# A change to a kernel

A Trainium2 kernel in raw Bass. Each change is traced through the code before it is run; then its result is given, and at the end why.

## The inputs

From the reference program:

~~~python
D_MODEL = 1024
BATCH = 1
SEQ = 2048
DEPTH = 1
DEC_BATCH = 1
DEC_SEQ = 64
PAST_LEN = 128
CHUNK = 64
CONV_CH = 512
CONV_WIDTH = 31
N_HEADS = 8
HEAD_DIM = 64
ATTN_W = N_HEADS * HEAD_DIM
MIX_W = CONV_CH + ATTN_W
IN_COLS = 2 * CONV_CH + 3 * ATTN_W
D_FF = 4 * D_MODEL
Q_BLOCK = 128
EPS = 1e-6
kernel_name = "hymba_conformer_stickbreaking_stream_step"
_drawn_inputs = setup_inputs
def setup_inputs(seed: int = 0) -> dict:
    key = jax.random.key(seed)
    ks = jax.random.split(key, 20)
    f32 = jnp.float32
    def nrm(k, shape, scale):
        return jax.random.normal(k, shape, f32) * scale
    return {
        "x_prompt": nrm(ks[0], (BATCH, SEQ, D_MODEL), 1.0),
        "x_sample": nrm(ks[1], (DEC_BATCH, DEC_SEQ, D_MODEL), 1.0),
        "cache_k": nrm(ks[2], (DEPTH, DEC_BATCH, PAST_LEN, N_HEADS, HEAD_DIM), 1.0),
        "cache_v": nrm(ks[3], (DEPTH, DEC_BATCH, PAST_LEN, N_HEADS, HEAD_DIM), 1.0),
        "state_conv": nrm(ks[4], (DEPTH, DEC_BATCH, CONV_WIDTH - 1, CONV_CH), 0.5),
        "g_mix": 1.0 + nrm(ks[5], (DEPTH, D_MODEL), 0.02),
        "w_in": nrm(ks[6], (DEPTH, D_MODEL, IN_COLS), D_MODEL ** -0.5),
        "w_dw": nrm(ks[7], (DEPTH, CONV_WIDTH, CONV_CH), CONV_WIDTH ** -0.5),
        "b_dw": nrm(ks[8], (DEPTH, CONV_CH), 0.02),
        "g_cn": 1.0 + nrm(ks[9], (DEPTH, CONV_CH), 0.02),
        "b_cn": nrm(ks[10], (DEPTH, CONV_CH), 0.02),
        "w_pw": nrm(ks[11], (DEPTH, CONV_CH, CONV_CH), CONV_CH ** -0.5),
        "g_q": 1.0 + nrm(ks[12], (DEPTH, HEAD_DIM), 0.02),
        "g_k": 1.0 + nrm(ks[13], (DEPTH, HEAD_DIM), 0.02),
        "w_out": nrm(ks[14], (DEPTH, MIX_W, D_MODEL), MIX_W ** -0.5),
        "g_ff": 1.0 + nrm(ks[15], (DEPTH, D_MODEL), 0.02),
        "w_ff1": nrm(ks[16], (DEPTH, D_MODEL, D_FF), D_MODEL ** -0.5),
        "w_ff2": nrm(ks[17], (DEPTH, D_FF, D_MODEL), D_FF ** -0.5),
    }
def setup_inputs(seed=0):
    import zlib
    import numpy as np
    out = dict(_drawn_inputs(seed))
    spreads = {}
    factors = {'b_dw': 3.84, 'g_cn': 6.157, 'b_cn': 6.816, 'g_q': 37.504, 'g_k': 7.89, 'g_ff': 3.448}
    for name, (base, spread) in spreads.items():
        noise = np.random.default_rng([zlib.crc32(name.encode()), seed]).standard_normal(out[name].shape)
        drawn = base * np.exp(spread * noise) if base else spread * noise
        out[name] = __import__('jax').numpy.asarray(drawn.astype(out[name].dtype))
    for name, factor in factors.items():
        out[name] = (out[name] * factor).astype(out[name].dtype)
    return out
~~~

## The kernel

This version passes the check below. Parts that the changes do not touch are left out, as marked.

~~~python
import concourse.bass as bass
from concourse import mybir
from collections import namedtuple
from contextlib import ExitStack
F32 = mybir.dt.float32
F32R = mybir.dt.float32r
ALU = mybir.AluOpType
ACT = mybir.ActivationFunctionType
AX = mybir.AxisListType
P = 128
D = 1024
KD = D // P
SEQ, DEC, PAST = 2048, 64, 128
NH, HD = 8, 64
AW = NH * HD
CC, CW = 512, 31
CB = CC // P
# ... lines 18 to 20 left out
BANK = 512
CHUNK = 512
NC = SEQ // CHUNK
TMAX = CHUNK + DEC
# ... lines 25 to 27 left out
SMP = CHUNK + HIST
CVW = SMP + DEC
NO_LIMIT, EXCLUDED = 3e38, -1e4
KIB = 1024
NEVER = 10 ** 9
def tiles(c):
    t = [(P * i, P) for i in range(CHUNK // P)]
    return t + [(CHUNK, DEC)] if c == NC - 1 else t
def splits(c):
# ... lines 37 to 43 stand in the diff
    for c in range(NC):
        for kind in range(2 if c == NC - 1 else 1):
            seq = []
            for head in range(NH):
                for p in range(1 if kind else 2):
                    for s in range(0 if kind else c, -1, -1):
                        rows = [(0, DEC)] if kind else [(P * i, P) for i in (2 * p, 2 * p + 1)]
                        for t, (q0, r) in enumerate(rows):
# ... lines 52 to 62 stand in the diff
ATT = attention()
def passes(c):
    return [ATT[c, kind] for kind in range(2 if c == NC - 1 else 1)]
def att_steps_total(c):
    return sum(len(seq) + TAIL for seq in passes(c))
def att_piece(c, step, delay):
    for seq in passes(c):
        if step < len(seq) + TAIL:
            k = step - delay
            return seq[k] if 0 <= k < len(seq) else None
        step -= len(seq) + TAIL
    return None
def att_end(c, what):
    q = passes(c)[-1][-1]
    return {"z": q.z, "v": q.v, "o": q.o, "m": q.m}[what] + 1
# ... lines 78 to 122 left out
    for n, (kind, c, j) in enumerate(W):
# ... lines 124 to 129 left out
def ticks():
    at, t = {}, 0.0
# ... lines 132 to 151 left out
    kind, c, j = W[n]
    nt = len(tiles(c))
# ... lines 154 to 156 left out
    if kind in "kvq":
# ... lines 158 to 173 left out
def build(nc, x_prompt, x_sample, cache_k, cache_v, state_conv, g_mix, w_in, w_dw, b_dw, g_cn, b_cn, w_pw,
# ... lines 175 to 177 left out
    with ctx:
# ... lines 179 to 242 left out
        a_v = place("a_v", [P, SEQ // P, P], F32R, o_a + 8 * KIB)
# ... lines 244 to 246 left out
        aT_lo = place("aT_lo", [P, 2, 4, 2 * P], F32R, o_a + 30 * KIB)
# ... lines 248 to 250 left out
        osb = place("osb", [P, 2 * P], F32, o_o)
        ohl = place("ohl", [P, 2, 2 * P], F32R, o_o + KIB)
# ... lines 253 to 261 left out
        ps = ctx.enter_context(nc.psum_tensor("ps", [P, 8, BANK], F32))
# ... lines 263 to 268 left out
        mix_d = nc.dram_tensor("mix_scratch", [2, KD, P, SEQ + DEC], F32).ap()
# ... lines 270 to 302 left out
        z_ps, z_msk, s_sg, s_edge, s_scan, s_a, t_ps, t_hi, t_lo, v_ps, o_cp, o_sum, o_hi, o_lo, o_st = (
            sem(n) for n in ("z_ps", "z_msk", "s_sg", "s_edge", "s_scan", "s_a", "t_ps", "t_hi", "t_lo", "v_ps", "o_cp",
# ... lines 305 to 342 left out
        def k_loads(c, s, head):
            return 16 * (NH * (c - s) + head + 1)
        def q_loads(q):
            return 16 * (q.hp // 3 + 1)
        def ff_bank(c, e, n):
# ... lines 348 to 353 stand in the diff
        def tap_order():
            left, order = [CW] * CB, []
            while len(order) < TAPS:
                can = min(len(order) // EARLY + 1, CB)
                for k in range(can):
                    room = can == CB or len(order) < EARLY * can
                    if left[k] and room:
                        order.append((k, CW - left[k]))
# ... lines 362 to 374 left out
        def _(sp):
# ... lines 376 to 380 left out
            at = {"load": 0, "store": 0}
            def slab_source(kind, j):
                if kind == "ag":
                    col = (j % 2) * CC + j // 2 * P
                    return w_in_k[:, :, col:col + P]
                if kind in "kvq":
                    col = 2 * CC + {"k": 1, "v": 2, "q": 0}[kind] * AW
                    return w_in_k[:, 2 * j:2 * j + 2, col:col + AW]
# ... lines 389 to 395 left out
            def load_slab(n):
# ... lines 397 to 402 left out
                if n in FIRST:
                    src = slab_source(kind, j)
                    dst = w_raw[:, slot, SLAB:2 * SLAB].rearrange("p (a b) -> p a b", a=src.shape[1])
                    sp.dma_start(dst, src).then_inc(w_in_s[slot], 16)
# ... lines 407 to 429 left out
            def load_x(c, i):
                q0, r = tiles(c)[i]
                src = x_prompt[0, c * CHUNK + q0:c * CHUNK + q0 + r, :] if i < 4 else x_sample[0]
                if i >= 2:
                    sp.wait_ge(n_tp[0], 2 * (4 * c + i - 1))
                sp.dma_start(xin[0:r, i % 2, :], src).then_inc(x_in[i % 2], 16)
            def load_resid(c, i):
# ... lines 437 to 439 left out
                src = x_prompt[0, c * CHUNK + q0:c * CHUNK + q0 + r, :] if i < 4 else x_sample[0]
                dst = resid[0:r, i, :] if i < 4 else rsample[0:r, 0, :]
                sp.dma_start(dst, src).then_inc(resid_in[i], 16)
            def store_y(c, i):
# ... lines 444 to 446 left out
                src = resid[0:r, i, :] if i < 4 else rsample[0:r, 0, :]
                sp.dma_start(dst, src).then_inc(y_out[i], 16)
# ... lines 449 to 451 left out
            def kvq(c):
# ... lines 453 to 457 left out
                for s in range(len(evs) + 4):
# ... lines 459 to 473 left out
                    if 0 <= s - 3 < len(evs):
                        sec, i, m = evs[s - 3]
                        q0, r = tl[i]
                        if sec != "v":
                            sp.wait_ge(kqT_ok, 2 * (kq0 + m + 1))
                            src = kqT[:, m % 2, :, 0:r].bitcast(F32)
                        if sec == "k":
                            dst = k_d[:, :, t0 + q0:t0 + q0 + r] if i < 4 else ks_d[:, :, PAST:PAST + DEC]
                            sp.dma_start(dst.rearrange("h p k -> p h k"), src).then_inc(kq_st[m % 2], 16)
                        elif sec == "q":
                            dst = q_d[:, :, :, t0 + q0:t0 + q0 + r]
                            sp.dma_start(dst[:, :, 0, :].rearrange("h p k -> p h k"), src).then_inc(kq_st[m % 2], 16)
                            for p0 in (0, HD):
                                sp.dma_start(dst[:, HD - p0:P - p0, 1, :].rearrange("h p k -> p h k"),
                                             src[p0:p0 + HD]).then_inc(kq_st[m % 2], 16)
            def load_keys(c, head, s):
                sp.dma_start(a_k[:, s * BANK:(s + 1) * BANK].bitcast(F32),
                             k_d[head, :, s * BANK:(s + 1) * BANK]).then_inc(k_in[s], 16)
            def load_values(c, head, s):
                sp.dma_start(a_v[:, 4 * s:4 * s + 4, :].bitcast(F32), v_d[head, :, 4 * s:4 * s + 4, :]).then_inc(v_in[s], 16)
            def load_queries(c, q):
                t = c * CHUNK + 2 * P * q.p
                sp.dma_start(a_q[:, q.hp % 3, :, :].bitcast(F32), q_d[q.head, :, :, t:t + 2 * P]).then_inc(q_in[q.hp % 3], 16)
            def load_running():
                sp.wait_ge(z_ps, ATT[NC - 1, 0][-1].z + 1)
                sp.dma_start(a_k[:, 0:NH * (PAST + DEC)].bitcast(F32).rearrange("p (h k) -> p h k", h=NH),
                             ks_d.rearrange("h p k -> p h k")).then_inc(run_kq, 16)
                for v in range(2):
                    sp.dma_start(s_q[:, v, :].bitcast(F32).rearrange("p (h k) -> p h k", h=NH),
                                 q_d[:, :, v, SEQ:SEQ + DEC].rearrange("h p k -> p h k")).then_inc(run_kq, 16)
                sp.wait_ge(v_ps, ATT[NC - 1, 0][-1].v + 1)
                for b, rows in ((0, P), (1, DEC)):
                    sp.dma_start(a_v[0:rows, b:2 * NH:2, :].bitcast(F32),
                                 vs_d[:, 0:rows, b, :].rearrange("h p k -> p h k")).then_inc(run_v, 16)
            def att_begin(c):
# ... lines 509 to 517 left out
                pairs = [q for q in ATT[c, 0] if q.t == 0 and q.diag]
                for q in pairs[:3]:
                    if q.hp >= 3:
                        sp.wait_ge(z_ps, att_end(c - 1, "z"))
                    load_queries(c, q)
            def att(c, step):
                q = att_piece(c, step, 1)
                if q and not q.kind:
# ... lines 526 to 532 stand in the diff
                            load_queries(c, later[0])
                q = att_piece(c, step, VALUES + 1)
                if q and not q.kind and q.p == 1 and q.ends and q.head + 1 < NH:
                    sp.wait_ge(v_ps, q.v + 1)
                    load_values(c, q.head + 1, q.a0 // BANK)
# ... lines 538 to 550 stand in the diff
                a, q0, w = pieces[n]
                sp.wait_ge(pw_lo, CB * c + ev + 1)
                sp.dma_start(mix_d[:, m, :, c * CHUNK + q0:c * CHUNK + q0 + w].rearrange("v p t -> p v t"),
                             pwo[:, ev % 2, :, 0:w].bitcast(F32)).then_inc(pw_st[ev % 2], 16)
            def load_mix(c):
                x = c // (NC - 1)
                n = TMAX if x else CHUNK
                t0 = c * CHUNK
                if c:
                    sp.wait_ge(f1_ps, 4 * FFE * c)
                for ev in range(2):
                    sp.wait_ge(pw_st[ev], 16 * (CB * (c + len(conv_pieces(c)))) // 2)
                if c == NC - 1:
# ... lines 564 to 570 stand in the diff
            def window(c):
                n = c + 1
                last_e = (FFE - 1) * slots_an_e(max(c, 0))
                begun = False
# ... lines 575 to 577 left out
                for s in range(window_slots(c)):
                    weights(TICK["win", c, s])
                    if n < NC:
# ... lines 581 to 588 left out
                                store_pw(n, ev)
                        if n == NC - 1 and s == 8:
                            sp.wait_ge(cvo_ok, 2)
                            sp.dma_start(ncv_prompt[0, 0], cvout[:, 0, :]).then_inc(cvo_out, 16)
# ... lines 593 to 615 stand in the diff
                    weights(TICK["out", c, s])
                    if c + 1 < NC and s >= 1 and s + 1 < len(tiles(c + 1)):
                        load_x(c + 1, s + 1)
            for i in range(4):
# ... lines 620 to 650 left out
        def _(pool):
            at = {"split": 0}
# ... lines 653 to 659 left out
            def norm_rstd(which, c, i):
# ... lines 661 to 665 left out
                nc.gpsimd.tensor_scalar(rstd[0:r, which, i:i + 1], ssum[0:r, which, i:i + 1], 1.0 / D, EPS,
                                        ALU.mult, ALU.add).then_inc(n_var[which], 1)
# ... lines 668 to 673 left out
            def kvq(c):
                kq0 = 8 * c
                for s, (sec, i, m) in enumerate(kvq_events(c)):
                    splits_until(TICK["kvq", c, s] + 2)
                    if m is not None:
# ... lines 679 to 688 left out
                        nc.gpsimd.tensor_scalar(hrs[0:rr, m % 2, :], hss[0:rr, m % 2, :], 1.0 / HD, EPS,
                                                ALU.mult, ALU.add).then_inc(kq_var, 1)
                        pool.wait_ge(kq_var, u + 1)
                        nc.gpsimd.tensor_tensor(hrs[0:rr, m % 2, :], hrs[0:rr, m % 2, :],
                                                neghalf[0:rr, :].to_broadcast([rr, NH]), ALU.pow).then_inc(kq_rs, 1)
            def ln(c, n, step):
# ... lines 695 to 697 left out
                if 0 <= k < CB:
# ... lines 699 to 701 left out
                    nc.gpsimd.tensor_scalar(cid[:, k % 2, 0:w], cacc[:, k, a:a + w], vecs[:, k, CW + 1:CW + 2],
                                            vecs[:, k, CW + 2:CW + 3], ALU.mult, ALU.add).then_inc(id_ok, 1)
# ... lines 704 to 721 left out
            def out(c):
                nt = len(tiles(c))
                for i in range(len(tiles(c + 1)) if c + 1 < NC else 0):
                    norm_rstd(0, c + 1, i)
                    splits_until(TICK["out", c, min(i, 2 * nt - 1)] + 2)
                for i in range(nt):
                    splits_until(TICK["out", c, nt + i] + 2)
                    norm_rstd(1, c, i)
# ... lines 730 to 748 left out
        def _(act):
            at = {"split": 0}
# ... lines 751 to 757 left out
            def norm_squares(which, c, i):
                u = 4 * c + i
                r = tiles(c)[i][1]
                if which:
                    act.wait_ge(out_add, 8 * c + len(tiles(c)) + i + 1)
                    src = resid[0:r, i, :] if i < 4 else rsample[0:r, 0, :]
                elif c == 0:
                    act.wait_ge(xf_in[i], 16)
                    src = xfirst[0:r, i, :]
                else:
                    act.wait_ge(x_in[i % 2], x_loads(c, i))
                    src = xin[0:r, i % 2, :]
# ... lines 770 to 804 left out
            def kvq(c):
# ... lines 806 to 813 left out
                for s in range(len(evs) + 3):
                    splits_until(TICK["kvq", c, min(s, len(evs) - 1)] + 2)
                    if s < len(evs):
# ... lines 817 to 819 left out
                        src = ps[0:r, 4 + s % 4, :]
# ... lines 821 to 828 left out
                        else:
# ... lines 830 to 833 left out
                            nc.scalar.activation(sqr[0:r, :], src, ACT.Square).then_inc(kq_sq, 1)
                            nc.scalar.copy(raw_kq[0:r, m % 2, :], src).then_inc(kvq_cp, 1)
                    if 1 <= s <= len(evs):
                        sec, i, m = evs[s - 1]
                        r = tl[i][1]
                        if sec == "v":
# ... lines 840 to 842 left out
                            nc.scalar.copy(vpack[0:r, :, 0:HD],
                                           vout[0:r, i % 2, :].rearrange("p (h d) -> p h d", h=NH)).then_inc(v_hi, 1)
                        else:
# ... lines 846 to 848 left out
                            nc.scalar.copy(packed[0:r, m % 2, :, 0:HD],
                                           kn[0:r, m % 2, :].rearrange("p (h d) -> p h d", h=NH)).then_inc(pk_hi, 1)
# ... lines 851 to 860 left out
            def ln(c, n, step):
# ... lines 862 to 890 left out
                if 0 <= k < CB:
                    act.wait_ge(cm_ok, CB * lb + k + 1)
                    nc.scalar.copy(cT_hi[:, k, a:a + w], cacc[:, k, a:a + w]).then_inc(c_hi, 1)
            def pw(c, m):
                pieces = conv_pieces(c)
                for n, (a, q0, w) in enumerate(pieces):
# ... lines 897 to 900 left out
                    nc.scalar.copy(pwo[:, ev % 2, 0, 0:w], ps[:, T_BANK + ev % 2, 0:w]).then_inc(pw_hi, 1)
            def att_sigmoids(c, step):
                q = att_piece(c, step, 0)
                if q is None:
                    return
                act.wait_ge(z_ps, q.z + 1)
                if q.diag:
# ... lines 908 to 916 left out
            def att_later(c, step):
                q = att_piece(c, step, TURN)
                if q:
# ... lines 920 to 924 left out
                    if full:
                        ins = nc.scalar.copy(aT_hi[:, q.v % 2, 0:full, q.t * P:q.t * P + q.r],
                                             bank[:, 0:full * q.r].rearrange("p (a b) -> p a b", a=full))
                    if q.n % P:
                        w = q.n % P
# ... lines 930 to 950 stand in the diff
                sp_ = splits(max(c, 0))
                ns = len(sp_)
                x = c // (NC - 1) if c >= 0 else 0
                se = slots_an_e(max(c, 0))
                for s in range(window_slots(c)):
                    splits_until(TICK["win", c, s] + 2)
                    e, pos = s // se, s % se
                    if n < NC:
# ... lines 959 to 962 left out
                        if n == NC - 1 and s == 7:
                            for m in (2 * len(tiles(n)) - 2, 2 * len(tiles(n)) - 1):
                                act.wait_ge(kq_st[m % 2], kq_stores(n, m))
                            for q in range(2):
                                act.wait_ge(cvo_ps, q + 1)
                                nc.scalar.copy(cvout[:, q, :], ps[0:HIST, T_BANK + q, :]).then_inc(cvo_ok, 1)
# ... lines 969 to 987 left out
                    if group is not None:
                        act.wait_ge(f_sq, f + 1)
                        nc.scalar.copy(hid_hi[x][:, j, s0:s0 + w], bank).then_inc(f_hi, 1)
                    for step in steps[:1]:
                        att_later(n, step)
                    for step in steps[1:]:
                        att_sigmoids(n, step)
# ... lines 995 to 1001 stand in the diff
                        norm_squares(0, c + 1, i)
                    if i:
                        norm_hi(0, c + 1, i - 1)
                    splits_until(TICK["out", c, min(i, 2 * nt - 1)] + 2)
                for i in range(nt):
                    splits_until(TICK["out", c, nt + i] + 2)
                    norm_squares(1, c, i)
                    if i:
                        norm_hi(1, c, i - 1)
                if c == NC - 1:
                    norm_hi(1, c, nt - 1)
# ... lines 1013 to 1016 left out
            nc.scalar.copy(vecs[:], ps[:, 4, 0:CB * (CW + 3)].rearrange("p (a b) -> p a b", a=CB)).then_inc(vec_ok, 1)
            act.wait_ge(vec_t, 2)
            nc.scalar.copy(uT[:, :, SMP:SMP + HIST], ps[:, 5, 0:CB * HIST].rearrange("p (a b) -> p a b", a=CB)).then_inc(vec_ok, 1)
            act.wait_ge(ck_in, 16)
            nc.scalar.copy(packed[:, 0, :, 0:HD], kn[:, 0, :].rearrange("p (h d) -> p h d", h=NH)).then_inc(ck_hi, 1)
            act.wait_ge(cv_in, 16)
            nc.scalar.copy(cv_pack[:, :, 0:HD], cv_raw[:].rearrange("p (h d) -> p h d", h=NH)).then_inc(cv_hi, 1)
            for q in range(2):
                act.wait_ge(ckT_ps, q + 1)
                nc.scalar.copy(ckT[:, 4 * q:4 * q + 4, :],
# ... lines 1027 to 1037 left out
        def _(dve):
            def norm_scale(which, c, i):
# ... lines 1040 to 1044 left out
                if which:
                    if i >= 2:
                        dve.wait_ge(n_tp[1], 2 * (u - 1))
                    src, dst = resid[0:r, i, :] if i < 4 else rsample[0:r, 0, :], xn[0:r, i % 2, :]
                else:
                    src = dst = xfirst[0:r, i, :] if c == 0 else xin[0:r, i % 2, :]
# ... lines 1051 to 1062 left out
            def convolve(c, xs):
                wd = CVW if c == NC - 1 else CHUNK
                for x in xs:
                    k, tap = taps_in_order[x]
                    if tap == 0:
                        nc.vector.tensor_scalar(cacc[:, k, 0:wd], uT[:, k, 0:wd], vecs[:, k, 0:1],
                                                vecs[:, k, CW:CW + 1], ALU.mult, ALU.add).then_inc(taps, 1)
                    else:
                        dve.wait_ge(taps, TAPS * c + taps_in_order.index((k, tap - 1)) + 1)
                        nc.vector.scalar_tensor_tensor(out=cacc[:, k, 0:wd], in0=uT[:, k, tap:tap + wd],
                                                       scalar=vecs[:, k, tap:tap + 1], in1=cacc[:, k, 0:wd],
                                                       op0=ALU.mult, op1=ALU.add).then_inc(taps, 1)
            def ag(c):
                sp_ = splits(c)
                ns = len(sp_)
                if c:
                    dve.wait_ge(taps, TAPS * c)
                    nc.vector.tensor_copy(uT[:, :, 0:HIST], uT[:, :, CHUNK:CHUNK + HIST]).then_inc(hist_ok, 1)
# ... lines 1081 to 1100 left out
            def kvq(c):
# ... lines 1102 to 1107 left out
                for s in range(len(evs) + 1):
# ... lines 1109 to 1117 left out
                    if s >= 1:
# ... lines 1119 to 1125 left out
                        else:
                            dve.wait_ge(v_hi, 4 * c + pi + 1)
                            nc.vector.tensor_tensor(vpack[0:pr, :, HD:P],
                                                    vout[0:pr, pi % 2, :].rearrange("p (h d) -> p h d", h=NH),
                                                    vpack[0:pr, :, 0:HD].bitcast(F32), ALU.subtract).then_inc(v_lo, 1)
# ... lines 1131 to 1145 left out
            def ln(c, n, step):
                a, q0, w = conv_pieces(c)[n]
                lb = c + n
                if step == 1:
                    dve.wait_ge(mean_ps, lb + 1)
                    for k in range(CB):
                        nc.vector.scalar_tensor_tensor(out=cacc[:, k, a:a + w], in0=ps[:, Z_BANK, 0:w], scalar=-1.0 / CC,
                                                       in1=cacc[:, k, a:a + w], op0=ALU.mult, op1=ALU.add).then_inc(xc_ok, 1)
                if step == 3:
                    dve.wait_ge(var_ps, lb + 1)
                    nc.vector.tensor_scalar(lnv[:, 0:w], ps[:, Z_BANK + 1, 0:w], 1.0 / CC, EPS, ALU.mult, ALU.add).then_inc(var_ok, 1)
                if step == 4:
# ... lines 1158 to 1163 left out
                    nc.vector.scalar_tensor_tensor(out=lnr[:, 0:w], in0=ntmp[:, 0:w], scalar=1.5, in1=lnr[:, 0:w],
                                                   op0=ALU.add, op1=ALU.mult).then_inc(lnr_ok, 1)
# ... lines 1166 to 1188 left out
            def att_mask(c, step):
                q = att_piece(c, step, 0)
                if q and q.diag:
# ... lines 1192 to 1194 left out
            def att_parts(c, step):
                q = att_piece(c, step, 1)
                if q:
# ... lines 1198 to 1200 left out
                    if not q.diag:
# ... lines 1202 to 1208 left out
                if q:
# ... lines 1210 to 1213 left out
                    if full:
                        ins = nc.vector.tensor_tensor(aT_lo[:, o, 0:full, q.t * P:q.t * P + q.r],
                                                      bank[:, 0:full * q.r].rearrange("p (a b) -> p a b", a=full),
                                                      aT_hi[:, o, 0:full, q.t * P:q.t * P + q.r].bitcast(F32), ALU.subtract)
                    if q.n % P:
                        w = q.n % P
                        ins = nc.vector.tensor_tensor(aT_lo[0:w, o, full, 0:q.r], bank[0:w, full * q.r:(full + 1) * q.r],
# ... lines 1221 to 1238 stand in the diff
                tl = tiles(cc)
                nt = len(tl)
                sp_ = splits(cc)
# ... lines 1242 to 1244 left out
                for s in range(window_slots(c)):
# ... lines 1246 to 1266 left out
                    if c >= 0 and pos >= 8:
# ... lines 1268 to 1271 left out
                        v = resid[0:r, i, hf * BANK:(hf + 1) * BANK] if i < 4 else rsample[0:r, 0, hf * BANK:(hf + 1) * BANK]
                        nc.vector.tensor_tensor(v, ps[0:r, ff_bank(c, e, 4 * ns + ev), :], v, ALU.add).then_inc(f2_add, 1)
# ... lines 1274 to 1282 left out
            def out(c):
                tl = tiles(c)
                nt = len(tl)
                following = len(tiles(c + 1)) if c + 1 < NC else 0
                def add(hf, i):
                    r = tl[i][1]
                    ev = hf * nt + i
                    if hf == 0:
                        dve.wait_ge(resid_in[i], 16 * ((c if i < 4 else 0) + 1))
                    dve.wait_ge(out_ps, 8 * c + ev + 1)
                    v = resid[0:r, i, hf * BANK:(hf + 1) * BANK] if i < 4 else rsample[0:r, 0, hf * BANK:(hf + 1) * BANK]
                    nc.vector.tensor_tensor(v, ps[0:r, ev % 4, :], v, ALU.add).then_inc(out_add, 1)
                for i in range(max(nt, following + 1)):
                    if i < following:
                        norm_scale(0, c + 1, i)
                    if i < nt:
                        add(0, i)
                    if 1 <= i <= following:
                        norm_lo(0, c + 1, i - 1)
                for i in range(nt):
                    add(1, i)
                    if i >= 1:
                        norm_lo(1, c, i - 1)
                    norm_scale(1, c, i)
                if c == NC - 1:
                    norm_lo(1, c, nt - 1)
            dve.wait_ge(gains_in, 32)
            nc.vector.tensor_scalar(gq[:], gq[:], HD ** -0.5, None, ALU.mult).then_inc(hist_ok, 1)
            nc.vector.memset(uT[:, :, 0:HIST], 0.0).then_inc(hist_ok, 1)
            dve.wait_ge(ck_hi, 1)
            nc.vector.tensor_tensor(packed[:, 0, :, HD:P], kn[:, 0, :].rearrange("p (h d) -> p h d", h=NH),
                                    packed[:, 0, :, 0:HD].bitcast(F32), ALU.subtract).then_inc(ck_lo, 1)
            dve.wait_ge(cv_hi, 1)
            nc.vector.tensor_tensor(cv_pack[:, :, HD:P], cv_raw[:].rearrange("p (h d) -> p h d", h=NH),
                                    cv_pack[:, :, 0:HD].bitcast(F32), ALU.subtract).then_inc(cv_lo, 1)
# ... lines 1318 to 1328 left out
        def _(pe):
# ... lines 1330 to 1337 left out
            def norm_turn(which, c, i):
                u = 4 * c + i
                r = tiles(c)[i][1]
                src = xn[0:r, i % 2, :] if which else xfirst[0:r, i, :] if c == 0 else xin[0:r, i % 2, :]
# ... lines 1342 to 1373 left out
            def kvq(c):
# ... lines 1375 to 1382 left out
                for s in range(len(evs) + 2):
                    if s < len(evs):
# ... lines 1385 to 1389 left out
                        for k in range(KD):
                            wh, wl = slab(sec, c, k // 2)
                            c0 = (k % 2) * AW
# ... lines 1393 to 1441 left out
            def scores(c, q):
                if q.kind:
                    if q.head == 0:
                        pe.wait_ge(run_kq, 48)
                else:
                    if q.p == 0 and q.t == 0:
                        pe.wait_ge(k_in[q.a0 // BANK], k_loads(c, q.a0 // BANK, q.head))
                    if q.t == 0 and q.diag:
                        pe.wait_ge(q_in[q.hp % 3], q_loads(q))
                if q.z >= 2:
                    pe.wait_ge(s_sg, q.z - 1)
                for v in range(2):
                    if q.kind:
                        x, k0 = s_q[:, v, q.head * DEC:(q.head + 1) * DEC], q.head * (PAST + DEC)
                    else:
                        x, k0 = a_q[:, q.hp % 3, v, q.t * P:(q.t + 1) * P], q.a0
# ... lines 1458 to 1467 left out
            def values(c, q):
                if not q.ends:
                    return
                if q.kind:
                    if q.head == 0:
                        pe.wait_ge(run_v, 32)
# ... lines 1474 to 1490 stand in the diff
                if q := att_piece(c, step, 0):
                    scores(c, q)
                if q := att_piece(c, step, TURN):
# ... lines 1494 to 1496 left out
            def window(c):
# ... lines 1498 to 1512 left out
                for s in range(window_slots(c)):
                    e, pos = s // se, s % se
                    if n < NC:
# ... lines 1516 to 1521 left out
                        if n == NC - 1 and s == 1:
                            for q, col in enumerate((CHUNK, SMP + DEC)):
                                for k in range(CB):
                                    ins = nc.tensor.transpose(ps[0:HIST, T_BANK + q, k * P:(k + 1) * P],
                                                              uT[:, k, col:col + HIST], ident[:])
# ... lines 1527 to 1547 left out
                    elif c >= 0:
# ... lines 1549 to 1556 left out
                        for k in range(4):
# ... lines 1558 to 1560 left out
                            c0 = hf * BANK
# ... lines 1562 to 1567 left out
            def out(c):
                tl = tiles(c)
                nt = len(tl)
                x = c // (NC - 1)
                hi, lo = mixT[x]
                following = len(tiles(c + 1)) if c + 1 < NC else 0
                pe.wait_ge(o_lo, att_end(c, "o"))
                if c:
                    pe.wait_ge(f2_add, 8 * FFE * c)
                for hf in range(2):
                    for i, (q0, r) in enumerate(tl):
                        ev = hf * nt + i
                        if ev >= 4:
                            pe.wait_ge(out_add, 8 * c + ev - 3)
                        o = ps[0:r, ev % 4, :]
                        for k in range(KD):
                            if ev == 0 and k % 4 == 0:
                                pe.wait_ge(mix_in[k // 4], 32 * (c + 1))
                            wh, wl = slab("out", c, 4 * hf + k // 2)
                            c0 = (k % 2) * BANK
                            nc.tensor.matmul(o, hi[:, k, q0:q0 + r], wh[:, c0:c0 + BANK], start=k == 0, stop=False)
                            nc.tensor.matmul(o, lo[:, k, q0:q0 + r], wh[:, c0:c0 + BANK], start=False, stop=False)
                            ins = nc.tensor.matmul(o, hi[:, k, q0:q0 + r], wl[:, c0:c0 + BANK], start=False, stop=k == KD - 1)
                        ins.then_inc(out_ps, 1)
                        if hf == 0 and i < following:
                            norm_turn(0, c + 1, i)
                        if hf and i:
                            norm_turn(1, c, i - 1)
                    if hf == 0 and following > nt:
                        norm_turn(0, c + 1, nt)
# ... lines 1598 to 1623 left out
def kernel(**inputs):
# ... lines 1625 to 1629 left out
    for name in _INS:
        a = np.ascontiguousarray(inputs[name])
        arrays[f"in_{name}"] = a
        args.append(nc.dram_tensor(f"in_{name}", a.shape, mybir.dt.from_np(a.dtype), kind="ExternalInput").ap())
    for i, shape in enumerate(_OUTS):
        args.append(nc.dram_tensor(f"out_{i}", shape, F32, kind="ExternalOutput").ap())
# ... lines 1636 to 1638 left out
~~~

## The check

Each version is built for the chip and then run in the instruction-level simulator with its race detector on. The run must end, and the outputs must be finite and agree with the reference within bounds. A version can fail by a data race, a semaphore race, a deadlock, NaN or inf, wrong values, a read of memory that it has not written, or a refusal by the build. The simulator fills memory that was never written with NaN and refuses most reads of bytes that still belong to an earlier tile. The race detector takes semaphore waits and drains, with what follows from them, as order. Queue order serves between TensorE's matmuls and transposes, except in the row-tile case below; on another engine it does not order a compute instruction's write after an earlier compute instruction's read, whatever the distance. It also counts as data races, when nothing orders them, two engines on one PSUM bank and 32-partition quadrant, reads included; two matmuls from different row tiles of one tiling mode into one bank and quadrant; and two Pool instructions in which different Q7 cores both read or both write the same 16 partitions, the cores being counted from each operand's start partition. A wait on an engine's compute instruction covers its earlier compute instructions. Most reads of SBUF or PSUM bytes last written under another tensor's name are refused, padding included.

## Change 1, to the kernel above

~~~diff
--- before.py
+++ after.py
@@ -37,7 +37,7 @@
     return [(0, TMAX // 2), (TMAX // 2, TMAX // 2)] if c == NC - 1 else [(0, CHUNK)]
 def conv_pieces(c):
     return [(0, 0, CHUNK)] + ([(SMP, CHUNK, DEC)] if c == NC - 1 else [])
-Piece = namedtuple("Piece", "z kind head p t q0 r a0 n diag last ends m v o hp")
+Piece = namedtuple("Piece", "z kind head p t q0 r a0 n diag ends out m v o hp final")
 TURN, VALUES, TAIL = 3, 5, 9
 def attention():
     out, z, m, v, o, hp = {}, 0, 0, 0, 0, 0
@@ -52,11 +52,13 @@
                             diag = kind == 1 or s == c
                             n = PAST + DEC if kind else q0 + P if diag else BANK
                             ends = t == len(rows) - 1
-                            seq.append(Piece(z, kind, head, p, t, q0, r, s * BANK, n, diag, s == 0, ends, m, v, o, hp))
+                            final = s == 0 and ends
+                            brought = final and (kind == 0 or head == NH - 1)
+                            seq.append(Piece(z, kind, head, p, t, q0, r, s * BANK, n, diag, ends, brought, m, v, o, hp, final))
                             z += 1
                             m += diag
                             v += ends
-                    o += 1
+                    o += kind == 0 or head == NH - 1
                     hp += 1
             out[c, kind] = seq
     return out
@@ -348,6 +350,14 @@
             before = sum(FFE * (4 * len(splits(cc)) + 2 * len(tiles(cc))) for cc in range(c))
             return (before + e * (4 * len(splits(c)) + 2 * len(tiles(c))) + n) % 3
         Z_BANK, T_BANK, O_BANK = 3, 5, 7
+        def out_stores(c):
+            return 16 * (att_end(c, "o") + (c == NC - 1))
+        def halves(q):
+            if not q.kind:
+                me = q.head % 2 * HD
+                return [(me, lambda x: x[:, 0:2 * P], lambda x: x)]
+            return [(h * HD, lambda x, h=h: x.rearrange("p (b h t) -> p b h t", h=2, t=DEC)[:, :, h, :],
+                     lambda x: x.rearrange("p (b t) -> p b t", t=DEC)) for h in range(2)]
         TAPS = CB * CW
         EARLY = 11
         LATE = 2 * LN0
@@ -526,7 +536,7 @@
                     if q.p == 1 and q.ends and q.head + 1 < NH:
                         sp.wait_ge(z_ps, q.z + 1)
                         load_keys(c, q.head + 1, q.a0 // BANK)
-                    if q.last and q.ends:
+                    if q.final:
                         later = [x for x in ATT[c, 0] if x.hp == q.hp + 3]
                         if later:
                             sp.wait_ge(z_ps, q.z + 1)
@@ -538,13 +548,17 @@
                 if c == NC - 1 and step == len(ATT[c, 0]) + VALUES + 1:
                     load_running()
                 q = att_piece(c, step, VALUES + 3)
-                if q and q.last and q.ends:
+                if q and q.out:
                     sp.wait_ge(o_lo, q.o + 1)
-                    me = q.head % 2 * HD
-                    w = DEC if q.kind else 2 * P
-                    col = SEQ if q.kind else c * CHUNK + 2 * P * q.p
-                    sp.dma_start(mix_d[:, CB + q.head // 2, me:me + HD, col:col + w].rearrange("v p t -> p v t"),
-                                 ohl[me:me + HD, :, 0:w].bitcast(F32)).then_inc(o_st, 16)
+                    if q.kind:
+                        for v in range(2):
+                            sp.dma_start(mix_d[v, CB:KD, :, SEQ:SEQ + DEC].rearrange("b p t -> p b t"),
+                                         ohl[:, v, :].bitcast(F32).rearrange("p (b t) -> p b t", t=DEC)).then_inc(o_st, 16)
+                    else:
+                        me = q.head % 2 * HD
+                        col = c * CHUNK + 2 * P * q.p
+                        sp.dma_start(mix_d[:, CB + q.head // 2, me:me + HD, col:col + 2 * P].rearrange("v p t -> p v t"),
+                                     ohl[me:me + HD, :, :].bitcast(F32)).then_inc(o_st, 16)
             def store_pw(c, ev):
                 pieces = conv_pieces(c)
                 m, n = ev // len(pieces), ev % len(pieces)
@@ -564,7 +578,7 @@
                     sp.wait_ge(z_ps, att_end(c, "z"))
                 for b in range(2):
                     if b:
-                        sp.wait_ge(o_st, 16 * att_end(c, "o"))
+                        sp.wait_ge(o_st, out_stores(c))
                     for v in range(2):
                         sp.dma_start(mixT[x][v][:, 4 * b:4 * b + 4, 0:n].bitcast(F32),
                                      mix_d[v, 4 * b:4 * b + 4, :, t0:t0 + n].rearrange("b p t -> p b t")).then_inc(mix_in[b], 16)
@@ -593,23 +607,25 @@
                             sp.dma_start(ncv_sample[0, 0], cvout[:, 1, :]).then_inc(cvo_out, 16)
                         if c >= 0 and s == last_e + 9:
                             load_mix(n)
+                            load_norm(n)
                     if c >= 0 and s > last_e + 9 and (s - last_e - 9) % 2 == 0:
                         store_y(c, (s - last_e - 9) // 2 - 1)
                 if c < 0:
                     load_mix(0)
+                    load_norm(0)
                 else:
                     store_y(c, len(tiles(c)) - 1)
                     if n < NC:
                         for i in range(4):
                             load_resid(n, i)
-            def out(c):
-                nt = len(tiles(c))
-                sp.wait_ge(o_st, 16 * att_end(c, "o"))
+            def load_norm(c):
                 load_gain(c, 1)
                 if c + 1 < NC:
                     load_gain(c + 1, 0)
                     for i in range(2):
                         load_x(c + 1, i)
+            def out(c):
+                nt = len(tiles(c))
                 if c == NC - 1:
                     load_resid(c, 4)
                 for s in range(2 * nt):
@@ -930,21 +946,20 @@
                         ins = nc.scalar.copy(aT_hi[0:w, q.v % 2, full, 0:q.r], bank[0:w, full * q.r:(full + 1) * q.r])
                     ins.then_inc(t_hi, 1)
                 q = att_piece(c, step, VALUES + 1)
-                if q and q.last and q.ends:
-                    w = DEC if q.kind else 2 * P
-                    mine = q.head % 2 * HD
+                if q and q.out:
                     act.wait_ge(o_sum, q.o + 1)
                     if q.o:
                         act.wait_ge(o_st, 16 * q.o)
-                    nc.scalar.copy(ohl[mine:mine + HD, 0, 0:w], osb[mine:mine + HD, 0:w]).then_inc(o_hi, 1)
+                    me = slice(0, P) if q.kind else slice(q.head % 2 * HD, q.head % 2 * HD + HD)
+                    nc.scalar.copy(ohl[me, 0, :], osb[me, :]).then_inc(o_hi, 1)
                 q = att_piece(c, step, VALUES)
-                if q and q.last and q.ends:
-                    w = DEC if q.kind else 2 * P
+                if q and q.out:
                     act.wait_ge(v_ps, q.v + 1)
                     if q.o:
                         act.wait_ge(o_lo, q.o)
-                    mine = q.head % 2 * HD
-                    nc.scalar.copy(osb[mine:mine + HD, 0:w], ps[HD - mine:P - mine, O_BANK, 0:w]).then_inc(o_cp, 1)
+                    for me, there, here in halves(q):
+                        ins = nc.scalar.copy(here(osb[me:me + HD, :]), there(ps[HD - me:P - me, O_BANK, :]))
+                    ins.then_inc(o_cp, 1)
             def window(c):
                 n = c + 1
                 nt = len(tiles(max(c, 0)))
@@ -995,7 +1010,7 @@
                         att_later(n, step)
             def out(c):
                 nt = len(tiles(c))
-                act.wait_ge(o_st, 16 * att_end(c, "o"))
+                act.wait_ge(o_st, out_stores(c))
                 following = len(tiles(c + 1)) if c + 1 < NC else 0
                 for i in range(following + 1):
                     if i < following:
@@ -1221,18 +1236,18 @@
                                                       aT_hi[0:w, o, full, 0:q.r].bitcast(F32), ALU.subtract)
                     ins.then_inc(t_lo, 1)
                 q = att_piece(c, step, VALUES + 2)
-                if q and q.last and q.ends:
-                    w = DEC if q.kind else 2 * P
-                    me = slice(q.head % 2 * HD, q.head % 2 * HD + HD)
+                if q and q.out:
+                    me = slice(0, P) if q.kind else slice(q.head % 2 * HD, q.head % 2 * HD + HD)
                     dve.wait_ge(o_hi, q.o + 1)
-                    nc.vector.tensor_tensor(ohl[me, 1, 0:w], osb[me, 0:w], ohl[me, 0, 0:w].bitcast(F32),
+                    nc.vector.tensor_tensor(ohl[me, 1, :], osb[me, :], ohl[me, 0, :].bitcast(F32),
                                             ALU.subtract).then_inc(o_lo, 1)
                 q = att_piece(c, step, VALUES + 1)
-                if q and q.last and q.ends:
-                    w = DEC if q.kind else 2 * P
-                    me = slice(q.head % 2 * HD, q.head % 2 * HD + HD)
+                if q and q.out:
                     dve.wait_ge(o_cp, q.o + 1)
-                    nc.vector.tensor_tensor(osb[me, 0:w], ps[me, O_BANK, 0:w], osb[me, 0:w], ALU.add).then_inc(o_sum, 1)
+                    for me, there, here in halves(q):
+                        home = here(osb[me:me + HD, :])
+                        ins = nc.vector.tensor_tensor(home, there(ps[me:me + HD, O_BANK, :]), home, ALU.add)
+                    ins.then_inc(o_sum, 1)
             def window(c):
                 n = c + 1
                 cc = max(c, 0)
@@ -1474,17 +1489,17 @@
                 elif q.p == 0:
                     pe.wait_ge(v_in[q.a0 // BANK], k_loads(c, q.a0 // BANK, q.head))
                 pe.wait_ge(t_lo, q.z + 1)
-                if q.diag and q.o:
+                if q.diag and q.o and (not q.kind or q.head == 0):
                     pe.wait_ge(o_sum, q.o)
                 blocks = unit_blocks(q)
-                width = DEC if q.kind else 2 * P
+                at, width = (q.head * DEC, DEC) if q.kind else (0, 2 * P)
                 for b, w in blocks:
                     c0 = P if not q.kind and q.diag and b * P >= q.n - P else 0
                     vb = q.head * 2 + b if q.kind else q.a0 // P + b
                     for src in (aT_hi, aT_lo):
                         first = q.diag and b == 0 and src is aT_hi
-                        final = q.last and b == blocks[-1][0] and src is aT_lo
-                        ins = nc.tensor.matmul(ps[:, O_BANK, c0:width], a_v[0:w, vb, :], src[0:w, q.v % 2, b, c0:width],
+                        final = q.final and b == blocks[-1][0] and src is aT_lo
+                        ins = nc.tensor.matmul(ps[:, O_BANK, at + c0:at + width], a_v[0:w, vb, :], src[0:w, q.v % 2, b, c0:width],
                                                start=first, stop=final)
                 ins.then_inc(v_ps, 1)
             def att(c, step):
~~~

### Trace

1. Hunks in order.
- `Piece` drops `last` and gains `out` and `final`.
- `attention()`: `final = s == 0 and ends`; `out` is `final` for kind 0 and only head 7 for kind 1; `o` counts one output for all eight sample heads.
- New `out_stores(c)` and `halves(q)` (views of `osb` and `ps[:, O_BANK]`).
- SP `att`: `q.final` for the query prefetch; the sample store becomes two DMAs from `ohl[:, v, :]` to `mix_d[v, 4:8, :, 2048:2112]`, each +16 on `o_st`.
- `load_mix`: the `o_st` wait uses `out_stores`.
- SP `window`/`out`: `load_gain` and `load_x(c+1, 0..1)` move into `load_norm`, called after `load_mix`; the `o_st` wait in `out` goes.
- ACT `att_later`: `ohl` copy over 128 partitions for kind 1; `osb` copy through `halves`; ACT `out` waits `out_stores`.
- DVE: `o_lo` subtract and `o_sum` add, same views.
- PE `values`: the `o_sum` wait only for head 0 of kind 1; head h writes columns 64h..64h+63 of bank 7.

2. Counts. NC = 4. Kind 0 has 16 outputs a chunk, so `att_end(c, "o")` = 16, 32, 48 for c = 0..2. The sample pieces all carry o = 64, so `att_end(3, "o")` = 65. Stores on `o_st`: 64 prompt DMAs reach 1024, the two sample DMAs reach 1056. `out_stores(3)` = 16·(65+1) = 1056, and `out_stores(0)` = 256. They agree. `pe.wait_ge(o_lo, att_end(c, "o"))` asks 65 at c = 3; `o_lo` gets 64 + 1 increments.

3. Can a wait on `o_st` be met by the wrong DMA? ACT waits `16 * q.o` = 1024 before its `ohl` copy for o = 64. The sample stores issue only after `o_lo` ≥ 65, which follows `o_hi` ≥ 65, which follows that wait. The two sample DMAs fly together, but the only later waits ask 1056, their full sum. No partial value is waited on.

4. PSUM flags in bank 7. For kind 1 every piece has `diag`, so each head's first matmul has `start=True`, and `final` holds for every head (s = 0, one row). The Trainium skill, "PSUM — Partial Sum Buffer", states that a first matmul clears the written-bits of the whole bank on its quadrants, not the data, and warns that two groups open at once in one bank and quadrant cannot both begin with such a matmul. Are two open here? `values` issues head h's four matmuls (blocks of 128 and 64 keys, hi and lo) together, the last with `stop`. Head h+1 starts in a later step. The Trainium skill, "TensorE: Matmul & The Clock Gate", states that matmuls start and end in program order. So head 0's columns 0..63 are finished when head 1 clears the bits, and the bytes remain. Inside head 3: the start writes 192..255 and sets those bits, the next three add. All start at partition 0, so no second row tile is involved. Head 7 writes 448..511, the end of the 512-column bank. All 128 partitions × 512 columns are written.

5. The dropped `o_sum` wait for heads 1..7. Who else touches bank 7 meanwhile? Output 63 is read by ACT (`o_cp` 64) and then DVE (`o_sum` 64, after `dve.wait_ge(o_cp, q.o + 1)`). Head 0 waits `o_sum` ≥ 64, and heads 1..7 follow on the PE queue. The next reader is ACT at head 7, behind `act.wait_ge(v_ps, q.v + 1)`; a wait on that matmul covers the earlier ones. DVE reads after `o_cp` ≥ 65, so ACT and DVE never share the bank.

6. `halves` layout for kind 1. `p (b h t)` with h = 2, t = 64 over 512 columns gives b = 4, column = (2b+h)·64, which is head 2b+h. For h = 0: ACT copies `ps[64:128]` heads 0, 2, 4, 6 into `osb[0:64]` as [64, 4, 64]; DVE adds `ps[0:64]`. For h = 1: `ps[0:64]` odd heads into `osb[64:128]`; DVE adds `ps[64:128]`. That is hi plus lo for each head, with `osb` 256 = 4·64 columns wide. The store puts partition p, block b at `mix_d[v, 4+b, p]`, equal to the old `CB + head // 2`, `me = head % 2 * HD`.

7. Neighbours on one engine. The two ACT copies write partitions 0..63 and 64..127 of `osb`, disjoint; `o_cp` sits on the second and covers the first. The two DVE adds are disjoint in the same way. Writes after reads: the `osb` writes wait `o_lo` ≥ 64, which follows `o_hi` 64, so all earlier `osb` readers of both halves are done. The `ohl[:, 0, :]` write waits `o_st` ≥ 1024, covering both halves; the `ohl[:, 1, :]` write waits `o_hi` ≥ 65. Every byte that the stores read is written under the name `ohl` first.

8. Operand legality. Each DVE add has one PSUM input and one SBUF input, fp32. The subtract takes `osb` and `ohl` both from partition 0. The PSUM views step 128 elements inside the bank. The ACT partition shift is 64, quadrant-aligned. The DMAs are [128, 4, 64] on both sides, fp32 after `bitcast`, 256-byte runs.

9. Deadlock in the pipeline? Heads 1..7 lose a wait, and `o_cp`, `o_sum`, `o_hi`, `o_lo` fire once at head 7's steps +5, +6, +6, +7; the store is at +8, inside TAIL = 9.

10. `load_norm` moved earlier. The removed wait in `out` was `o_st` ≥ end of chunk c. `load_norm(n)` follows `load_mix(n)`, whose b = 1 trip holds `sp.wait_ge(o_st, out_stores(c))` on the same queue, so the loads keep that order; `load_mix` also waits `f1_ps` ≥ `4 * FFE * c`. `load_x(n+1, 0..1)` writes `xin` slots 0 and 1 with no wait of its own. Their last readers are the norm of chunk n, whose `norm_turn(0, n, i)` on PE precedes chunk n's attention matmuls, which `o_st` follows. For n = 2 the loads are `load_x(3, 0..1)`; for n = 3 none. Order of `x_in` increments is unchanged, since `load_x(c+1, 2..)` still comes in `out`.

11. What changes is that the loads now precede `store_y(c, ·)` and `load_resid(n, ·)` of the same window and the last FF slots. The body of `load_gain`, and where `xin` and the gain buffers are placed, are in lines left out; no claim rests on them. Of the printed lines, `store_y` reads `resid`/`rsample`, a different name. `load_resid(3, 4)` lost the direct wait, but `load_mix(3)` waited 1056 earlier on SP.

12. Weighing. Counts, bank-7 flags, layout and waits close on printed lines. The riskiest new access is heads 1..7 writing bank 7 without an `o_sum` wait and the single read of all eight groups; head 0's `pe.wait_ge(o_sum, q.o)` and `act.wait_ge(v_ps, q.v + 1)` close it. The remaining exposure is the earlier `load_norm`, ordered by the `o_st` wait in `load_mix`; a race there would come from unprinted placement. The forecast is a pass.

Verdict before the run: it passes the check (chance of passing: 80 in 100).

### Result

The version passed the check. It also gave the right result on a Trainium2 chip.

## Why change 1 passed

A near version failed with a data race:

~~~text
PsumBankConflict: PSUM bank conflict (core 0): PE WRITE(ps) and the earlier DVE READ(ps) both use PSUM bank 7, partitions 0-31, and nothing orders them: the earlier instruction is DVE instruction #215 and engine PE is only synchronized with DVE instructions through #214.
Prior Instruction I-9376 : DVE TensorTensor wait:S[o_cp]>=1 out=[dt.float32@osb_118_set:[[256, 64], [1, 256]]] in=[dt.float32@ps_set+3584:[[4096, 64], [1, 256]], dt.float32@osb_118_set:[[256, 64], [1, 256]]] op=AluOpType.add  update:S[o_sum]++1
[cut]
~~~

From that version to this one (the hunks that bear on the fault; 6 others are left out):

~~~diff
--- before.py
+++ after.py
@@ -349,6 +351,12 @@
             return (before + e * (4 * len(splits(c)) + 2 * len(tiles(c))) + n) % 3
         Z_BANK, T_BANK, O_BANK = 3, 5, 7
-        def o_at(q):
-            return q.o % 2 * 2 * P
+        def out_stores(c):
+            return 16 * (att_end(c, "o") + (c == NC - 1))
+        def halves(q):
+            if not q.kind:
+                me = q.head % 2 * HD
+                return [(me, lambda x: x[:, 0:2 * P], lambda x: x)]
+            return [(h * HD, lambda x, h=h: x.rearrange("p (b h t) -> p b h t", h=2, t=DEC)[:, :, h, :],
+                     lambda x: x.rearrange("p (b t) -> p b t", t=DEC)) for h in range(2)]
         TAPS = CB * CW
         EARLY = 11
@@ -567,5 +579,5 @@
                 for b in range(2):
                     if b:
-                        sp.wait_ge(o_st, 16 * att_end(c, "o"))
+                        sp.wait_ge(o_st, out_stores(c))
                     for v in range(2):
                         sp.dma_start(mixT[x][v][:, 4 * b:4 * b + 4, 0:n].bitcast(F32),
@@ -1000,5 +1011,5 @@
             def out(c):
                 nt = len(tiles(c))
-                act.wait_ge(o_st, 16 * att_end(c, "o"))
+                act.wait_ge(o_st, out_stores(c))
                 following = len(tiles(c + 1)) if c + 1 < NC else 0
                 for i in range(following + 1):
@@ -1226,16 +1237,16 @@
                     ins.then_inc(t_lo, 1)
                 q = att_piece(c, step, VALUES + 2)
-                if q and q.last and q.ends:
-                    w = DEC if q.kind else 2 * P
-                    me = slice(q.head % 2 * HD, q.head % 2 * HD + HD)
+                if q and q.out:
+                    me = slice(0, P) if q.kind else slice(q.head % 2 * HD, q.head % 2 * HD + HD)
                     dve.wait_ge(o_hi, q.o + 1)
-                    nc.vector.tensor_tensor(ohl[me, 1, 0:w], osb[me, 0:w], ohl[me, 0, 0:w].bitcast(F32),
+                    nc.vector.tensor_tensor(ohl[me, 1, :], osb[me, :], ohl[me, 0, :].bitcast(F32),
                                             ALU.subtract).then_inc(o_lo, 1)
                 q = att_piece(c, step, VALUES + 1)
-                if q and q.last and q.ends:
-                    w = DEC if q.kind else 2 * P
-                    me = slice(q.head % 2 * HD, q.head % 2 * HD + HD)
+                if q and q.out:
                     dve.wait_ge(o_cp, q.o + 1)
-                    nc.vector.tensor_tensor(osb[me, 0:w], ps[me, O_BANK, o_at(q):o_at(q) + w], osb[me, 0:w], ALU.add).then_inc(o_sum, 1)
+                    for me, there, here in halves(q):
+                        home = here(osb[me:me + HD, :])
+                        ins = nc.vector.tensor_tensor(home, there(ps[me:me + HD, O_BANK, :]), home, ALU.add)
+                    ins.then_inc(o_sum, 1)
             def window(c):
                 n = c + 1
@@ -1479,8 +1490,8 @@
                     pe.wait_ge(v_in[q.a0 // BANK], k_loads(c, q.a0 // BANK, q.head))
                 pe.wait_ge(t_lo, q.z + 1)
-                if q.diag and q.o >= 2:
-                    pe.wait_ge(o_sum, q.o - 1)
+                if q.diag and q.o and (not q.kind or q.head == 0):
+                    pe.wait_ge(o_sum, q.o)
                 blocks = unit_blocks(q)
-                width = DEC if q.kind else 2 * P
+                at, width = (q.head * DEC, DEC) if q.kind else (0, 2 * P)
                 for b, w in blocks:
                     c0 = P if not q.kind and q.diag and b * P >= q.n - P else 0
~~~

The weak place is PSUM bank 7, which PE writes and which ACT and DVE read. The rule comes from the check and from the Trainium skill, "PSUM — Partial Sum Buffer": two engines on one bank and quadrant collide even at disjoint columns.

The near version alternated columns by `o_at(q)` (0 or 256) and waited `pe.wait_ge(o_sum, q.o - 1)` only for `q.o >= 2`. Output 1 therefore had no wait on `o_sum`. The message names I-9376, the DVE add of output 0 (`wait:S[o_cp]>=1`, `ps_set+3584` = 7·512, so column 0). The PE write is cut from the message. Among the `values` matmuls it can only belong to output 1: those of output 0 precede the add through `v_ps` and `o_cp`, and output 2 waits `o_sum` ≥ 1. Its columns are not printed; `o_at` gives 256 for output 1, the other half of the bank.

This version keeps `pe.wait_ge(o_sum, q.o)` for every prompt output after the first, so output 1 waits for that add, which itself follows ACT's copy through `o_cp`.

The wait is dropped only for sample heads 1..7, where the bank has no reader. Head 0 waits `o_sum` ≥ 64. The other heads follow in PE queue order into columns 64h..64h+63. ACT reads in one pair of copies, behind `act.wait_ge(v_ps, q.v + 1)` of head 7, and DVE follows `o_cp` ≥ 65. Each head's group ends before the next `start`, which clears bits and leaves the data.

The trace in hindsight. Step 5 decided it: it listed the readers of bank 7 and tied each to a wait, with step 4 closing the written-bits and step 2 the counts (65 outputs, 1024 then 1056 on `o_st`). Step 4 took the blocks of 128 and 64 keys from `unit_blocks`, whose lines are left out. Step 10 leaned on the PE order of `norm_turn` before the attention matmuls, partly in left-out lines. Step 11 left open the body of `load_gain` and the placement of `xin` and the gains; the pass with the race detector on settles that the earlier `load_norm` raised no race.

To carry over. When a PE wait before a matmul into a PSUM bank is dropped or loosened, list every ACT and DVE read or write of that bank and quadrant, whatever its columns, and find the wait that orders each against the write. Several groups may share the bank without a wait between them when all run on one row tile, each has its own columns and ends before the next starts, and other engines touch the bank only after the last.
